# Top-k bit vector moved into a PSUM bank shared with projection transposes, and the last output quarter's layernorm tail reordered with merged stores

A Trainium2 kernel in Tile, reviewed for correctness before it was run.

## The reference

~~~python
import math
import jax, jax.numpy as jnp
from jax import lax
import numpy as np
D_MODEL = 1024
BATCH = 1
SEQ = 1024
DEPTH = 1
DEC_BATCH = 1
DEC_SEQ = 32
PAST_LEN = 128
CHUNK = 64
D_MIX = D_MODEL
CONV_DIM = D_MIX // 2
CONV_WIDTH = 3
N_HEADS = 8
HEAD_DIM = (D_MIX - CONV_DIM) // N_HEADS
N_KV_HEADS = 2
GROUP = N_HEADS // N_KV_HEADS
N_IDX_HEADS = 8
IDX_DIM = 64
TOPK_MAX = 256
N_BUCKETS = 32
REL_MAX_DIST = 128
D_FF = 4 * D_MODEL
Q_BLOCK = 128
ALPHA = (2 * DEPTH) ** 0.25
BETA = (8 * DEPTH) ** -0.25
LN_EPS = 1e-5
NEG = -1e30
SPLIT_SIZES = (CONV_DIM, CONV_DIM, CONV_DIM, N_HEADS * HEAD_DIM, N_KV_HEADS * HEAD_DIM,
               N_KV_HEADS * HEAD_DIM, N_IDX_HEADS * IDX_DIM, IDX_DIM, N_IDX_HEADS)
D_IN_PROJ = sum(SPLIT_SIZES)
kernel_name = "hybrid_conv_dsa_streaming_step"
def _split_points():
    pts, acc = [], 0
    for s in SPLIT_SIZES[:-1]:
        acc += s
        pts.append(acc)
    return pts
def _layernorm(x, g, b):
    xf = x.astype(jnp.float32)
    mu = jnp.mean(xf, axis=-1, keepdims=True)
    xc = xf - mu
    var = jnp.mean(xc * xc, axis=-1, keepdims=True)
    y = xc * lax.rsqrt(var + LN_EPS) * g.astype(jnp.float32) + b.astype(jnp.float32)
    return y.astype(x.dtype)
def _t5_bucket(rel):
    nb = N_BUCKETS // 2
    ret = (rel > 0).astype(jnp.int32) * nb
    n = jnp.abs(rel)
    max_exact = nb // 2
    nf = jnp.maximum(n, 1).astype(jnp.float32)
    large = max_exact + (jnp.log(nf / max_exact) / math.log(REL_MAX_DIST / max_exact)
                         * (nb - max_exact)).astype(jnp.int32)
    large = jnp.minimum(large, nb - 1)
    return ret + jnp.where(n < max_exact, n, large)
def _gather_rows(a, idx):
    return jax.vmap(lambda ab, ib: ab[ib])(a, idx)
def _sparse_attend(q, qi, wi, k, v, ki, q_pos, k_top, rel_bias):
    Bn, T = q.shape[0], q.shape[1]
    L = k.shape[1]
    f32 = jnp.float32
    s = jnp.einsum('btnd,bld->btnl', qi.astype(f32), ki.astype(f32)) * (IDX_DIM ** -0.5)
    score = jnp.einsum('btnl,btn->btl', jax.nn.relu(s), wi.astype(f32))
    limit = jnp.minimum((q_pos // CHUNK + 1) * CHUNK, L)
    admissible = jnp.arange(L, dtype=jnp.int32)[None, :] < limit[:, None]
    score = jnp.where(admissible[None], score, -jnp.inf)
    _, idx = lax.top_k(score, k_top)
    valid = idx < limit[None, :, None]
    k_sel = _gather_rows(k, idx).astype(f32)
    v_sel = _gather_rows(v, idx).astype(f32)
    qg = q.reshape(Bn, T, N_KV_HEADS, GROUP, HEAD_DIM).astype(f32)
    logits = jnp.einsum('btgrd,btkgd->btgrk', qg, k_sel) * (HEAD_DIM ** -0.5)
    bucket = _t5_bucket(idx - q_pos[None, :, None])
    bias = rel_bias.astype(f32)[bucket]
    bias = bias.reshape(Bn, T, k_top, N_KV_HEADS, GROUP).transpose(0, 1, 3, 4, 2)
    logits = jnp.where(valid[:, :, None, None, :], logits + bias, NEG)
    p = jax.nn.softmax(logits, axis=-1)
    out = jnp.einsum('btgrk,btkgd->btgrd', p, v_sel)
    return out.reshape(Bn, T, N_HEADS * HEAD_DIM).astype(q.dtype)
def _attention(q, qi, wi, k, v, ki, q_pos, k_top, rel_bias):
    Bn, T = q.shape[0], q.shape[1]
    if T > Q_BLOCK and T % Q_BLOCK == 0:
        nb = T // Q_BLOCK
        def blk(a):
            return jnp.swapaxes(a.reshape((Bn, nb, Q_BLOCK) + a.shape[2:]), 0, 1)
        xs = (blk(q), blk(qi), blk(wi), q_pos.reshape(nb, Q_BLOCK))
        out = lax.map(lambda t: _sparse_attend(t[0], t[1], t[2], k, v, ki, t[3], k_top, rel_bias), xs)
        return jnp.swapaxes(out, 0, 1).reshape(Bn, T, N_HEADS * HEAD_DIM)
    return _sparse_attend(q, qi, wi, k, v, ki, q_pos, k_top, rel_bias)
def _layer(x, conv_prev, k_past, v_past, ki_past, pos0,
           w_in, conv_w, w_o, ln1_g, ln1_b, w_ff1, w_ff2, ln2_g, ln2_b, rel_bias):
    Bn, T, _ = x.shape
    proj = x @ w_in
    gb, gc, h, q, k, v, qi, ki, wi = jnp.split(proj, _split_points(), axis=-1)
    u = gc * h
    u_pad = jnp.concatenate([conv_prev.astype(u.dtype), u], axis=1)
    y = conv_w[0] * u_pad[:, 0:T]
    for j in range(1, CONV_WIDTH):
        y = y + conv_w[j] * u_pad[:, j:j + T]
    conv_out = gb * y
    new_conv = u_pad[:, -(CONV_WIDTH - 1):]
    q = q.reshape(Bn, T, N_HEADS, HEAD_DIM)
    k = k.reshape(Bn, T, N_KV_HEADS, HEAD_DIM)
    v = v.reshape(Bn, T, N_KV_HEADS, HEAD_DIM)
    qi = qi.reshape(Bn, T, N_IDX_HEADS, IDX_DIM)
    wi = wi * (N_IDX_HEADS ** -0.5)
    k_all = jnp.concatenate([k_past.astype(k.dtype), k], axis=1)
    v_all = jnp.concatenate([v_past.astype(v.dtype), v], axis=1)
    ki_all = jnp.concatenate([ki_past.astype(ki.dtype), ki], axis=1)
    L = k_all.shape[1]
    k_top = min(TOPK_MAX, L // 4)
    q_pos = pos0 + jnp.arange(T, dtype=jnp.int32)
    attn = _attention(q, qi, wi, k_all, v_all, ki_all, q_pos, k_top, rel_bias)
    mix = jnp.concatenate([conv_out, attn], axis=-1) @ w_o
    x = _layernorm(ALPHA * x + mix, ln1_g, ln1_b)
    hid = jax.nn.relu(x @ w_ff1)
    ff = (hid * hid) @ w_ff2
    x = _layernorm(ALPHA * x + ff, ln2_g, ln2_b)
    return x, k, v, ki, new_conv
def setup_inputs(seed: int = 0) -> dict:
    key = jax.random.key(seed)
    ks = jax.random.split(key, 20)
    f32 = jnp.float32
    nrm = lambda k, shape, s: jax.random.normal(k, shape, f32) * s
    return {
        "x_prompt": nrm(ks[0], (BATCH, SEQ, D_MODEL), 1.0),
        "x_sample": nrm(ks[1], (DEC_BATCH, DEC_SEQ, D_MODEL), 1.0),
        "cache_k": nrm(ks[2], (DEPTH, DEC_BATCH, PAST_LEN, N_KV_HEADS, HEAD_DIM), 1.0),
        "cache_v": nrm(ks[3], (DEPTH, DEC_BATCH, PAST_LEN, N_KV_HEADS, HEAD_DIM), 1.0),
        "cache_kidx": nrm(ks[4], (DEPTH, DEC_BATCH, PAST_LEN, IDX_DIM), 1.0),
        "state_conv": nrm(ks[5], (DEPTH, DEC_BATCH, CONV_WIDTH - 1, CONV_DIM), 1.0),
        "w_in": nrm(ks[6], (DEPTH, D_MODEL, D_IN_PROJ), D_MODEL ** -0.5),
        "conv_w": nrm(ks[7], (DEPTH, CONV_WIDTH, CONV_DIM), CONV_WIDTH ** -0.5),
        "w_o": nrm(ks[8], (DEPTH, D_MIX, D_MODEL), BETA * D_MIX ** -0.5),
        "ln1_g": 1.0 + nrm(ks[9], (DEPTH, D_MODEL), 0.02),
        "ln1_b": nrm(ks[10], (DEPTH, D_MODEL), 0.02),
        "w_ff1": nrm(ks[11], (DEPTH, D_MODEL, D_FF), D_MODEL ** -0.5),
        "w_ff2": nrm(ks[12], (DEPTH, D_FF, D_MODEL), BETA * D_FF ** -0.5),
        "ln2_g": 1.0 + nrm(ks[13], (DEPTH, D_MODEL), 0.02),
        "ln2_b": nrm(ks[14], (DEPTH, D_MODEL), 0.02),
        "rel_bias": nrm(ks[15], (N_BUCKETS, N_HEADS), 0.1),
    }
def reference(x_prompt, x_sample, cache_k, cache_v, cache_kidx, state_conv,
              w_in, conv_w, w_o, ln1_g, ln1_b, w_ff1, w_ff2, ln2_g, ln2_b, rel_bias):
    hp, hs = x_prompt, x_sample
    Bp = x_prompt.shape[0]
    pk, pv, pki, pc, sk, sv, ski, sc = [], [], [], [], [], [], [], []
    for l in range(DEPTH):
        lw = (w_in[l], conv_w[l], w_o[l], ln1_g[l], ln1_b[l], w_ff1[l], w_ff2[l], ln2_g[l], ln2_b[l], rel_bias)
        zero_conv = jnp.zeros((Bp, CONV_WIDTH - 1, CONV_DIM), hp.dtype)
        empty_kv = jnp.zeros((Bp, 0, N_KV_HEADS, HEAD_DIM), hp.dtype)
        empty_ki = jnp.zeros((Bp, 0, IDX_DIM), hp.dtype)
        hp, k_n, v_n, ki_n, c_n = _layer(hp, zero_conv, empty_kv, empty_kv, empty_ki, 0, *lw)
        pk.append(k_n); pv.append(v_n); pki.append(ki_n); pc.append(c_n)
        hs, k_n, v_n, ki_n, c_n = _layer(hs, state_conv[l], cache_k[l], cache_v[l], cache_kidx[l], PAST_LEN, *lw)
        sk.append(k_n); sv.append(v_n); ski.append(ki_n); sc.append(c_n)
    return (hp, hs, jnp.stack(pk), jnp.stack(pv), jnp.stack(pki), jnp.stack(pc),
            jnp.stack(sk), jnp.stack(sv), jnp.stack(ski), jnp.stack(sc))
_drawn_inputs = setup_inputs
def setup_inputs(seed=0):
    import zlib
    import numpy as np
    out = dict(_drawn_inputs(seed))
    spreads = {}
    factors = {'ln1_g': 2.73, 'ln1_b': 2.764, 'ln2_g': 2.748, 'ln2_b': 2.873, 'rel_bias': 8.0}
    for name, (base, spread) in spreads.items():
        noise = np.random.default_rng([zlib.crc32(name.encode()), seed]).standard_normal(out[name].shape)
        drawn = base * np.exp(spread * noise) if base else spread * noise
        out[name] = __import__('jax').numpy.asarray(drawn.astype(out[name].dtype))
    for name, factor in factors.items():
        out[name] = (out[name] * factor).astype(out[name].dtype)
    return out
~~~

## The kernel before

This version passed the check below.

Parts that the change does not touch are left out, as marked.

~~~python
import math
from contextlib import ExitStack
import numpy as np
import concourse.bass as bass
import concourse.tile as tile
from concourse import mybir
from concourse._compat import with_exitstack
F32 = mybir.dt.float32
F32R = mybir.dt.float32r
BF16 = mybir.dt.bfloat16
I32 = mybir.dt.int32
AF = mybir.ActivationFunctionType
OP = mybir.AluOpType
PSUM = bass.MemoryType.PSUM
DRAM = bass.MemoryType.DRAM
T, TP, TS, D = 1056, 1024, 32, 1024
KALL = 1184
CHUNKS = [(0, 384), (384, 384), (768, 288)]
H, Q = 528, 264
QUARTERS = [(792, Q), (528, Q), (264, Q), (0, Q)]
CLASSIC = (14, 30, 15, 31)
PAIRS = [(0, 1, 2, 3, 4), (5, 6, 7, 8, 9), (10, 11, 12, 13)]
IDX_CHUNKS = [(256, 384), (640, 416)]
Q_LO = 256
ALPHA = 2.0 ** 0.25
EPS = 1e-5
TB = 3
SB = 6
LB = 6
PB = 3
MMB, QKB, TRB, PVB = 1, 2, 3, 1
WB, RB = 3, 2
WB2, RB2, XR = 6, 3, 4
NEGP = -(2.0 ** 100)
LOWEST = -(2.0 ** 126)
BIG = 2.0 ** 127
KP = 160
PLAN = (
# ... lines 39 to 48 left out
MID = tuple("w00 w01 w02 x20 w03 w04 l10 l11 l12 x10 w05 w06 w07 l00 f00 f10 f01 l01 f11 f02 l02 f12 x00 tt "
# ... lines 50 to 52 left out
E = mybir.EngineType
ORDERED = {E.DVE, E.Activation, E.Pool, E.PE, E.SP}
def f32(ap):
    return ap.bitcast(F32)
@with_exitstack
def hybrid_layer(ctx, tc, xT, win, wkw, wo, w1, w2, ckT, cv, ckiT, scT, cw, lnp, rb, cst, oh,
                 yT, kT_o, vT_o, kiT_o, pc_o, sc_o):
    nc = tc.nc
    V, S, G, PE = nc.vector, nc.scalar, nc.gpsimd, nc.tensor
    consts = ctx.enter_context(tc.tile_pool(name="consts", bufs=1))
    dram = ctx.enter_context(tc.tile_pool(name="dram", bufs=1, space=DRAM))
    big = ctx.enter_context(tc.tile_pool(name="big", bufs=1))
    area = big.tile([128, 8 * T], F32R, name="area")
    small = ctx.enter_context(tc.tile_pool(name="small", bufs=3))
    early = ExitStack()
    wp = early.enter_context(tc.tile_pool(name="wp", side="right", bufs=WB))
    scr = early.enter_context(tc.tile_pool(name="scr", side="right", bufs=1))
    def new_whl():
        return wp.tile([128, 2, 512], F32R, name="whl")
    def new_wraw():
        return wp.tile([128, 512], F32, name="wraw", bufs=RB)
    phase1 = ExitStack()
    ph = phase1.enter_context(tc.tile_pool(name="ph", bufs=1))
    proj_phase = ExitStack()
    pa = proj_phase.enter_context(tc.tile_pool(name="pa", bufs=1))
    psum = proj_phase.enter_context(tc.tile_pool(name="psum", bufs=1, space=PSUM))
    def mm_ps():
        return psum.tile([128, 512], F32, name="mm", bufs=3)
    def qk_ps():
        return psum.tile([128, 512], F32, name="qk", bufs=4)
    def tr_ps():
        return psum.tile([128, 512], F32, name="tr", bufs=1)
    def split(raw, hi, lo, lo_eng=None, hi_eng=None):
        if hi_eng is None:
            S.activation(hi, raw, AF.Copy)
        else:
            hi_eng.tensor_copy(hi, raw)
        (lo_eng or G).tensor_tensor(lo, raw, f32(hi), op=OP.subtract)
    def load_w(src, K, M):
        his, los = [], []
        for k0 in range(0, K, 4):
            hl = new_whl()
            hi, lo = hl[:, 0, :4 * M], hl[:, 1, :4 * M]
            raw = new_wraw()[:, :4 * M]
            nc.sync.dma_start(raw, src[:, k0 * M:(k0 + 4) * M])
            split(raw, hi, lo)
            for k in range(4):
                his.append(hi[:, k * M:(k + 1) * M])
                los.append(lo[:, k * M:(k + 1) * M])
        return his, los
    def dense(ps, wh, wl, xh, xl, cols):
        K = len(xh)
        for k in range(K):
            a, b = xh[k][:, cols], xl[k][:, cols]
            PE.matmul(ps, wh[k], a, start=(k == 0), stop=False)
            PE.matmul(ps, wh[k], b, start=False, stop=False)
            PE.matmul(ps, wl[k], a, start=False, stop=(k == K - 1))
    def part(o, i, n):
        return area[:, o + i * n:o + i * n + n]
    def tmp(shape, name, dt=F32, bufs=TB):
        n = int(np.prod(shape[1:]))
        t = pa.tile([128, 1200], dt, name=name, tag="t", bufs=bufs)
# ... lines 115 to 118 left out
    def stg(shape, name, dt=F32):
        n = int(np.prod(shape[1:]))
        t = pa.tile([128, 384], dt, name=name, tag="g", bufs=SB)
# ... lines 122 to 125 left out
    def slot(shape, name, dt=F32R):
        n = int(np.prod(shape[1:]))
        t = pa.tile([128, T], dt, name=name, tag="s", bufs=8)
# ... lines 129 to 134 left out
    xt = [big.tile([128, 2, T], F32R, name=f"xh{i}", tag=f"big{i}") for i in range(4)]
# ... lines 136 to 139 left out
    def load_x(k, m, c0, n):
        raw = slot([128, m, n], "xraw", F32)
        nc.sync.dma_start(raw, xsrc[:, k:k + m, c0:c0 + n])
        split(raw, xt[k // 2][:, k % 2:k % 2 + m, c0:c0 + n], xl2[:, k:k + m, c0:c0 + n], lo_eng=V)
    for k in range(2):
# ... lines 145 to 148 left out
    cs = consts.tile([128, 384], F32, name="cs")
    nc.sync.dma_start(cs, cst)
    ident, anti, ones = cs[:, 0:128], cs[:, 128:256], cs[:, 256:384]
    lnw = consts.tile([128, 4, 8], F32, name="lnw")
    nc.scalar.dma_start(lnw, lnp)
    cwt = consts.tile([128, 4, 3], F32, name="cwt")
    nc.scalar.dma_start(cwt, cw)
    eps = consts.tile([128, 1], F32, name="eps")
    V.memset(eps, EPS)
    antir = consts.tile([128, 128], F32R, name="antir")
    S.activation(antir, anti, AF.Copy)
    for c0, n in CHUNKS[1:]:
        for k in range(0, 8, 2):
            load_x(k, 2, c0, n)
    def proj(src, M, chunks, evac, w=None):
        wh, wl = w or load_w(src, 8, M)
        for c0, n in chunks:
# ... lines 166 to 173 left out
    ckr = small.tile([64, 128], F32, name="ckr", bufs=1)
    nc.scalar.dma_start(ckr, ckiT)
    wi = consts.tile([128, 9, 8], F32, name="wi")
    def evac_kw(ps, c0, n):
        raw = stg([72, n], "kw_raw")
        V.tensor_copy(raw, ps[:72, :n])
        nc.sync.dma_start(kiT_o[:, c0:c0 + n], raw[:64])
        for t in range(max(2, c0 // 128), (c0 + n + 127) // 128):
            R = 128 if t < 8 else 32
            o = t * 128 - c0
            wt = tr_ps()
            PE.transpose(wt[:R, :8], raw[64:72, o:o + R], ident[64:72, 64:72])
            V.tensor_scalar(wi[:R, t, :], wt[:R, :8], float(np.float32(8 ** -0.5)), None, op0=OP.mult)
        for o, m, kc in key_col(c0, n):
            for p in (0, 64):
                S.activation(kih[p:p + 64, kc:kc + m], ps[:64, o:o + m], AF.Copy)
            V.tensor_tensor(kil[0:64, kc:kc + m], ps[:64, o:o + m], f32(kih[0:64, kc:kc + m]), op=OP.subtract)
            V.tensor_copy(kil[64:128, kc:kc + m], f32(kil[0:64, kc:kc + m]))
    for p in (0, 64):
        S.activation(kih[p:p + 64, 0:128], ckr, AF.Copy)
    V.tensor_tensor(kil[0:64, 0:128], ckr, f32(kih[0:64, 0:128]), op=OP.subtract)
    V.tensor_copy(kil[64:128, 0:128], f32(kil[0:64, 0:128]))
    proj(None, 72, CHUNKS, evac_kw, wk)
    def stack_evac(ps, n, even, odd):
        S.activation(even[0:64], ps[0:64, :n], AF.Copy, scale=0.125)
        S.activation(odd[64:128], ps[64:128, :n], AF.Copy, scale=0.125)
        V.scalar_tensor_tensor(even[64:128], ps[0:64, :n], 0.125, f32(even[0:64]), op0=OP.mult, op1=OP.subtract)
        V.scalar_tensor_tensor(odd[0:64], ps[64:128, :n], 0.125, f32(odd[64:128]), op0=OP.mult, op1=OP.subtract)
    qi = [slot([128, T - Q_LO], f"qi{h}") for h in range(8)]
    def index_queries(chunk):
# ... lines 204 to 212 left out
    def scores(t):
        R, N, k0 = (128, (t + 1) * 128, KP) if t < 8 else (32, 160, 0)
        s = ph.tile([128, N], F32, name=f"s{t}")
        score[t] = s[:R]
        for c, n in key_chunks(N):
            w = max(n, 256)
            for h in range(8):
# ... lines 220 to 225 left out
                if h == 0:
                    V.tensor_scalar(s[:R, c:c + n], ps[:R, :n], w_h, None, op0=OP.mult)
                else:
                    V.scalar_tensor_tensor(s[:R, c:c + n], ps[:R, :n], w_h, s[:R, c:c + n], op0=OP.mult, op1=OP.add)
# ... lines 230 to 235 left out
    rbt = small.tile([32, 8], F32, name="rbt", bufs=1)
# ... lines 237 to 241 left out
    far = small.tile([8, 1], F32, name="far", bufs=1)
    V.tensor_copy(far, ps[:8, 0:1])
    vb = stg([8, 384], "vb")
    V.tensor_scalar(vb, ps[:8, :384], far, None, op0=OP.subtract)
    vd = dram.tile([8, 384], F32, name="vd")
    nc.sync.dma_start(vd, vb)
    kh = [ph.tile([128, KALL], F32R, name=f"kh{g}") for g in range(2)]
    kl = [ph.tile([128, KALL], F32R, name=f"kl{g}") for g in range(2)]
    def key_split(src, kc, m):
        for g in range(2):
            a, b = slice(64 * g, 64 * g + 64), slice(64 - 64 * g, 128 - 64 * g)
            for p in (a, b):
                S.activation(kh[g][p, kc:kc + m], src[a], AF.Copy)
            V.tensor_tensor(kl[g][a, kc:kc + m], src[a], f32(kh[g][a, kc:kc + m]), op=OP.subtract)
            V.tensor_copy(kl[g][b, kc:kc + m], f32(kl[g][a, kc:kc + m]))
    ckr2 = stg([128, 128], "ckr2")
    nc.scalar.dma_start(ckr2, ckT)
    key_split(ckr2, 0, 128)
    def evac_k(ps, c0, n):
        raw = stg([128, n], "k_raw")
        S.activation(raw, ps[:, :n], AF.Copy)
        nc.sync.dma_start(kT_o[:, c0:c0 + n], raw)
        for o, m, kc in key_col(c0, n):
            key_split(ps[:, o:o + m], kc, m)
    proj(win[4], 128, CHUNKS, evac_k)
    vv = ph.tile([128, 10, 256], F32R, name="vv")
    def v_split(src, i, R):
        v3 = src.rearrange("p (g d) -> p g d", g=2)
        hi = vv[:R, i].rearrange("p (g d) -> p g d", g=4)[:, 0:4:3, :]
        S.activation(hi, v3, AF.Copy)
        V.tensor_tensor(vv[:R, i, 64:192].rearrange("p (g d) -> p g d", g=2), v3, f32(hi), op=OP.subtract)
    def evac_v(ps, c0, n):
        raw = stg([128, n], "v_raw")
        S.activation(raw, ps[:, :n], AF.Copy)
        nc.sync.dma_start(vT_o[:, c0:c0 + n], raw)
        for o in range(0, n, 128):
            R = min(128, n - o)
# ... lines 279 to 320 left out
    qd = dram.tile([8, 128, T], F32R, name="qd")
    for j in range(4):
        def evac_q(ps, c0, n, j=j):
            qe, qo = stg([128, n], "qe", F32R), stg([128, n], "qo", F32R)
            stack_evac(ps, n, qe, qo)
            nc.sync.dma_start(f32(qd[2 * j, :, c0:c0 + n]), f32(qe))
            nc.sync.dma_start(f32(qd[2 * j + 1, :, c0:c0 + n]), f32(qo))
        proj(win[18 + j], 128, CHUNKS, evac_q)
    conv0_h, conv0_l = [part(0, i, 384) for i in range(4)], [part(1536, i, 384) for i in range(4)]
    for i in range(4):
        G.tensor_copy(conv0_h[i], f32(conv_h[i][:, :384]))
        G.tensor_copy(conv0_l[i], f32(conv_l[i][:, :384]))
    z = [big.tile([128, 2, T], F32, name=f"z{i}", tag=f"big{i}") for i in range(4)]
    def w_o_conv(d, w, ch, cl, cols, chunk, xr):
        c0, n = chunk
        ps = mm_ps()
        dense(ps[:, :n], *w, ch, cl, cols)
        nc.scalar.dma_start(xr, xT[d * 128:d * 128 + 128, c0:c0 + n])
        V.scalar_tensor_tensor(z[d // 2][:, d % 2, c0:c0 + n], xr, ALPHA, ps[:, :n], op0=OP.mult, op1=OP.add)
    for d in range(8):
        w = load_w(wo[d][:, 0:512], 4, 128)
        for c0, n in CHUNKS[1:]:
            w_o_conv(d, w, conv_h, conv_l, slice(c0, c0 + n), (c0, n), stg([128, n], "xr"))
    def topk(ts, on_act):
        nb = len(ts)
        cand = small.tile([128, nb], I32, name="cand")
        cnt = small.tile([128, nb], F32, name="cnt")
        v = small.tile([128, nb], I32, name="v")
        dims = [(score[t], score[t].shape[0], score[t].shape[1], 256 if t < 8 else 40) for t in ts]
        V.memset(cnt, 0.0)
        def junk(R, N):
            return scr.tile([128, 768], F32, name="junka" if on_act else "junk").bitcast(BF16)[:R, :N]
        def scratch(R, n, name):
            return scr.tile([128, 768], F32, name=name)[:R, :n]
        for b in range(31, -1, -1):
            for i, (s, R, N, k) in enumerate(dims):
                c = 0.0 if b == 31 else f32(cand[:R, i:i + 1])
                if on_act:
                    S.activation(junk(R, N), s, AF.Sign, bias=c, scale=-1.0, accum_out=cnt[:R, i:i + 1])
                else:
                    V.tensor_scalar(junk(R, N), s, c, -float(k), op0=OP.is_ge, op1=OP.add, accum_out=cnt[:R, i:i + 1])
            w = -1.0 if b == 31 else float(1 << b)
            for i in (range(nb) if on_act else [slice(None)]):
                vi, ci, ni = (a[:, i:i + 1] if on_act else a for a in (v, cand, cnt))
                if on_act:
                    V.tensor_scalar(vi, ni, float(dims[i][2] - 2 * dims[i][3]), w, op0=OP.is_gt, op1=OP.mult)
                else:
                    V.tensor_scalar(vi, ni, 0.0, w, op0=OP.is_lt, op1=OP.mult)
                if b == 31:
                    V.tensor_scalar(ci, vi, 0x40000000, None, op0=OP.bitwise_xor)
                elif b and on_act:
                    V.tensor_scalar(ci, ci, vi, 1 << (b - 1), op0=OP.bitwise_xor, op1=OP.bitwise_xor)
                elif b:
                    V.scalar_tensor_tensor(ci, vi, 1 << (b - 1), ci, op0=OP.bitwise_xor, op1=OP.bitwise_xor)
                else:
                    V.tensor_tensor(ci, vi, ci, op=OP.bitwise_xor)
        if on_act:
            up = small.tile([128, 2, nb], F32, name="up", bufs=1)
# ... lines 379 to 388 left out
            x = small.tile([128, nb], I32, name="x", bufs=1)
            V.tensor_tensor(x, cand, up[:, 0].bitcast(I32), op=OP.bitwise_xor)
            V.tensor_tensor(x, x, v, op=OP.bitwise_and)
            V.tensor_tensor(cand, x, cand, op=OP.bitwise_xor)
        for i, (s, R, N, k) in enumerate(dims):
            th = f32(cand[:R, i:i + 1])
            V.tensor_scalar(junk(R, N), s, th, -float(k), op0=OP.is_gt, op1=OP.add, accum_out=cnt[:R, i:i + 1])
            lim = small.tile([128, 1], F32, name="lim", bufs=1)
            V.tensor_scalar(lim[:R], cnt[:R, i:i + 1], -NEGP, None, op0=OP.mult)
            prev = 0.0
            for c, n in key_chunks(N):
# ... lines 400 to 403 left out
                if c + n < N:
                    carry = small.tile([128, 1], F32, name="carry", bufs=1)
# ... lines 406 to 413 left out
    pb = phase1.enter_context(tc.tile_pool(name="pb", reuse_waits="tile", bufs=1))
    psums = ExitStack()
    psum_m = psums.enter_context(tc.tile_pool(name="psum_m", reuse_waits="tile", bufs=MMB, space=PSUM))
    psum_b = phase1.enter_context(tc.tile_pool(name="psum_b", reuse_waits="tile", bufs=1, space=PSUM))
    def mm_ps():
        return psum_m.tile([128, 512], F32, name="mm_b")
    def st_ps():
        return psum_m.tile([128, 512], F32, name="st_b", bufs=1)
    def qk_ps():
        return psum_b.tile([128, 512], F32, name="qk_b", bufs=QKB)
    def tr_ps():
        return psum_b.tile([128, 512], F32, name="tr_b", bufs=TRB)
    qs_, ao_, done = {}, {}, {}
    def load_q(t, g):
        R = 128 if t < 8 else 32
        qs_[t, g] = pb.tile([128, 4, R], F32R, name="q", bufs=3)
        G.dma_start(qs_[t, g], qd[4 * g:4 * g + 4, :, t * 128:t * 128 + R].rearrange("h p t -> p h t"))
    def pv_ps():
        return psum_b.tile([128, 512], F32, name="pv_b", bufs=PVB)
    hh, hl = [], []
    for g in range(2):
        hh.append(pb.tile([128, 4, 256], F32R, name=f"hh{g}"))
        hl.append(pb.tile([128, 4, 256], F32R, name=f"hl{g}"))
        hr = pb.tile([128, 4, 256], F32, name="hr", tag="pt", bufs=PB)
        va = vd[4 * g:4 * g + 4, :]
        nc.sync.dma_start(hr, bass.AP(tensor=va.tensor, offset=va.offset, ap=[[1, 128], [384, 4], [1, 256]]))
        split(hr, hh[g], hl[g])
        if g == 0:
            load_q(7, 0)
    edge = consts.tile([128, 256], F32, name="edge")
# ... lines 444 to 450 left out
    def att_softmax(t, g2):
# ... lines 452 to 459 left out
        mn = small.tile([128, 2, 2], F32, name="mn")
        ls = []
        for i in range(2):
            L = pb.tile([128, 1024], F32, name="L", tag="L", bufs=LB)[:R, :N]
# ... lines 464 to 479 left out
        sm = small.tile([128, 2], F32, name="sm")
        for h in range(2):
            S.activation(ls[h], ls[h], AF.Exp, bias=mn[:R, h, len(chunks) - 1:len(chunks)], scale=-1.0,
                         accum_out=sm[:R, h:h + 1])
        rs = small.tile([128, 2], F32, name="rs")
        V.reciprocal(rs[:R], sm[:R])
        G.tensor_scalar(ls[0], ls[0], rs[:R, 0:1], None, op0=OP.mult)
        S.activation(ls[1], ls[1], AF.Copy, scale=rs[:R, 1:2])
        return ls
    def att_values(t, g2, ls):
        R = 128 if t < 8 else 32
        kts = list(range(t + 1)) if t < 8 else [8, 9]
        g, q0 = g2 // 2, t * 128
        if g2 == 0:
            ao_[t] = pb.tile([128, 4, 128], F32, name="ao")
        ao = ao_[t]
        pv = pv_ps()
        for i0 in range(0, len(kts), 2):
            pair = kts[i0:i0 + 2]
            ps = tr_ps()
            for i, kt in enumerate(pair):
                K = 128 if kt < 9 else 32
# ... lines 502 to 504 left out
            pt = pb.tile([128, 2, 512], F32R, name="pt", tag="pt", bufs=PB)
            for i, K, w in ([(0, 128, 2 * R * len(pair))] if t < 8 else [(0, 128, 2 * R), (1, 32, 2 * R)]):
# ... lines 507 to 510 left out
                S.activation(pt[:K, 0, o], ps[:K, o], AF.Copy)
                V.tensor_tensor(pt[:K, 1, o], ps[:K, o], f32(pt[:K, 0, o]), op=OP.subtract)
            for i, kt in enumerate(pair):
                K = 128 if kt < 9 else 32
# ... lines 515 to 526 left out
        if g2 > 1:
            ch = CHUNKS[min(t // 3, 2)]
            k, c = slice(j, j + 2), slice(q0 - ch[0], q0 - ch[0] + R)
            split(ao[:, k, :R], at_part(ch, 0)[:, k, c], at_part(ch, 1)[:, k, c], lo_eng=V if t == 0 else G)
    def w_o_attn(d, c0, n, w=None):
        wh, wl = w or load_w(wo[d][:, 512:1024], 4, 128)
        ps = mm_ps()
# ... lines 534 to 537 left out
    def wide(name, n):
        return scr.tile([128, 768], F32, name=name).rearrange("p (a b) -> p a b", a=2)[:, :, :n]
    def ln_mean(c0, n, add_eng):
        cols = slice(c0, c0 + n)
        s1 = wide("junk", n)
        for i in range(1, 4):
            add_eng.tensor_tensor(s1, z[0][:, :, cols] if i == 1 else s1, z[i][:, :, cols], op=OP.add)
        mean = st_ps()
        for a in range(2):
            PE.matmul(mean[:, :n], ones, s1[:, a], start=(a == 0), stop=(a == 1))
        return mean
    def centred(c0, n, i, mean):
        zi = z[i][:, :, c0:c0 + n]
        V.tensor_tensor(zi, zi, mean[:, None, :n].to_broadcast([128, 2, n]), op=OP.subtract)
        sq = wide(("junka", "tie", "rank", "tie")[i], n)
        S.activation(sq, zi, AF.Square)
        return sq
    def ln_var(c0, n, add_eng, mean):
        s2 = centred(c0, n, 0, mean)
        for i in range(1, 4):
            add_eng.tensor_tensor(s2, s2, centred(c0, n, i, mean), op=OP.add)
# ... lines 559 to 562 left out
    def total(ps, d, a):
        PE.matmul(ps, ones, a, start=(d == 0), stop=(d == 7))
    def ln_var_pe(c0, n, mean):
        var = st_ps()
        for i in range(4):
# ... lines 568 to 571 left out
    def ln_scale(c0, n, var):
        rstd = scr.tile([128, 384], F32, name="rstd")
# ... lines 574 to 578 left out
    def conv_job(d):
        w = load_w(wo[d][:, 0:512], 4, 128)
        w_o_conv(d, w, conv0_h, conv0_l, slice(0, 384), CHUNKS[0],
                 scr.tile([128, 768], F32, name="tie")[:, :384])
# ... lines 583 to 622 left out
    wp2 = ctx.enter_context(tc.tile_pool(name="wp2", reuse_waits="tile", bufs=1))
    ff = ctx.enter_context(tc.tile_pool(name="ff", reuse_waits="tile", bufs=1))
    psum2 = psums.enter_context(tc.tile_pool(name="psum2", reuse_waits="tile", bufs=6, space=PSUM))
# ... lines 626 to 632 left out
    whl_ring = Ring((wp2.tile([128, WB2 * 1024], F32R, name="whl2"), 0, WB2), n=1024)
    wraw_ring = Ring((wp2.tile([128, RB2 * 512], F32, name="wraw2"), 0, RB2), n=512)
    xraw_t = wp2.tile([128, XR * H], F32, name="xraw2")
    xraw, r_ring = Ring((xraw_t, 0, XR), n=H), Ring((xraw_t, 0, 2 * XR), n=Q)
    B = 8 * H
    def part_tile(tag, dt, name):
        return (right[0] if tag == "t3" else ff).tile([128, B], dt, name=name, tag=tag)
# ... lines 640 to 643 left out
    def mm_ps():
        return psum2.tile([128, 512], F32, name="mm2")
# ... lines 646 to 649 left out
    zd = dram.tile([8, 128, T], F32, name="zd")
    hd = dram.tile([14, 7, 128, H], F32, name="hd")
    he = dram.tile([4, 128, T], F32, name="he")
# ... lines 653 to 682 left out
    def combine_x1():
        early.close()
        rp = ctx.enter_context(tc.tile_pool(name="rp", side="right", reuse_waits="tile", bufs=1))
        right.append(rp)
        right.append(rp.tile([128, 4096], F32, name="at"))
# ... lines 688 to 690 left out
        xf["t4"] = form_part(part_tile("12", F32R, "bt4"))
        def split_sum(name, i, raw, eng):
            hi = xf[name][:, 0, 2 * i:2 * i + 2]
            S.activation(hi, raw, AF.Copy)
# ... lines 695 to 713 left out
    acc_pool = ctx.enter_context(tc.tile_pool(name="acc", reuse_waits="tile", bufs=4, space=PSUM))
    def new_acc():
        return acc_pool.tile([128, 2, 512], F32, name="acc")[:, :, :Q]
# ... lines 717 to 733 left out
    rings = [big.tile([128, 4, H], F32, name=f"ring{i}", tag=f"big{i}") for i in range(4)]
# ... lines 735 to 806 left out
    FORM = {"11": 0, "21": 1, "22": 2, "t1": 3, "t2": 4, "t3": 5, "t4": 6}
# ... lines 808 to 831 left out
    def load_z(i):
        def f():
            z.append(big.tile([128, 2, T], F32, name=f"zz{i}", tag=f"big{i}"))
# ... lines 835 to 840 left out
    def keep(accs, ci, first):
        for d in range(4):
            if ci == 0 and first:
                S.activation(halves(rings2["u"].parts[d]), accs[d], AF.Copy)
            else:
                V.tensor_tensor(halves(rings2["u"].parts[d]), accs[d], halves(rings2["u"].parts[d]), op=OP.add)
    def add_z(m, half, scaled=False):
        def f(accs):
            for d in range(4):
# ... lines 850 to 854 left out
        return f
    def fold(d, m, half, eng):
        def f():
            zs = z_half(4 * m + d, half)
            eng.tensor_tensor(zs, zs, rings2["u"].parts[d], op=OP.add)
        return f
    def ff2_chunk(ci, pairs):
# ... lines 862 to 900 left out
        def by_features(form, xn, place, post, groups, lo_eng):
            got = {p: {} for p in pairs}
            def load(p):
                def f():
                    got[p]["raw"] = hidden_raw()
                    nc.sync.dma_start(got[p]["raw"], hd[p, FORM[xn]])
                return f
            def make(p):
# ... lines 909 to 922 left out
            def step(d, cs):
                acc = []
                def mm():
                    acc.append(new_acc())
                    for c in cs:
                        cols = slice(c * Q, c * Q + Q)
                        for i, p in enumerate(pairs):
                            wh, wl = (a[:, d * 128:d * 128 + 128] for a in got[p]["w"])
                            xhi, xlo = (a[:, cols] for a in got[p]["x"])
                            three(acc[0][:, c], wh, wl, xhi, xlo, i == 0, i == len(pairs) - 1)
                return Step(mm=[mm], post=[lambda: post(d, acc[0], cs)])
# ... lines 934 to 960 left out
        P6 = product(["21", "22"] if ends else [], form_s2, "b", "t2", lambda a: keep(a, ci, False))
        P7 = product([] if ends else ["21"], lambda p: add_w(A["11", p], A["21", p], OP.subtract), "c", "t3", add_z(1, 1, ci == 0))
        P4 = product([] if ends else ["22"], lambda p: A["22", p], "C", "t4", add_z(1, 0, ci == 0))
        if ends:
            P5 = by_features(lambda p: n1[p], "t1", place5, post5, [(p,) for p in pairs], lambda i: V)
            P3 = by_features(lambda p: add_w(A["12", p], n2[p], OP.subtract), "22", place3, post3, [pairs[:1], pairs[1:2], pairs[2:]],
                             lambda i: G if i % 2 else V)
            return P1, P2, P6, P7, P4, P5, P3
        P5 = product([], lambda p: n1[p], "d", "t1", add_z(1, 1))
        P3 = product([], lambda p: add_w(A["12", p], n2[p], OP.subtract), "D", "22", add_z(0, 1, ci == 0))
        return P1, P2, P6, P7, P4, P5, P3
    def run(steps, ahead, ahead_load):
# ... lines 973 to 985 left out
    def classic_x(e, half):
        got = []
        def load():
            got.append(ring2("ln").parts[e])
            nc.sync.dma_start(got[0], he[e, :, half * H:half * H + H])
        def prep():
            hi, lo = (area[:, i * H:i * H + H] for i in (4 * e + 2 * half, 4 * e + 2 * half + 1))
# ... lines 993 to 996 left out
    def classic_w(e, m):
        got = []
        def load():
            got.append(ring2("ln").parts[e][:, :512])
            nc.sync.dma_start(got[0], w2[CLASSIC[e], :, m * 512:m * 512 + 512])
        def prep():
            if not ew_parts:
# ... lines 1004 to 1008 left out
    def classic(d, half, c, ps):
        cols = slice(c * Q, c * Q + Q)
        o = d % 4 * 128
        for e in range(4):
            wh, wl = ew[e, d // 4]
            xhi, xlo = eh[e, half]
            three(ps, wh[:, o:o + 128], wl[:, o:o + 128], xhi[:, cols], xlo[:, cols], e == 0, e == 3)
    def unit(tag):
        return ring2("ln").parts[("s1", "s2", "sqa", "sqb", "rstd").index(tag)].rearrange("p (a b) -> p a b", a=2)
    def small_sum(pairs):
        ps = new_acc()[:, 0]
        for i, (a, b) in enumerate(pairs):
            PE.matmul(ps, a, b, start=(i == 0), stop=(i == len(pairs) - 1))
        return ps
    def scaled(c0, n, rstd, parts, eng):
        for i in parts:
            zi = z[i][:, :, c0:c0 + n]
            eng.tensor_tensor(zi, zi, rstd[:, None].to_broadcast([128, 2, n]), op=OP.mult)
    def out(c0, n, parts):
        for j in [2 * i + a for i in parts for a in range(2)]:
            zj = z[j // 2][:, j % 2, c0:c0 + n]
            S.activation(zj, zj, AF.Identity, scale=lnw[:, 2, j:j + 1], bias=lnw[:, 3, j:j + 1])
            nc.sync.dma_start(yT[j * 128:j * 128 + 128, c0:c0 + n], zj)
    def ln2_parts(c0, n, eng):
        cols = slice(c0, c0 + n)
        got = {}
        def total(i):
            def f():
                got["s1"] = unit("s1")
                G.tensor_tensor(got["s1"], z[0][:, :, cols] if i == 1 else got["s1"], z[i][:, :, cols], op=OP.add)
            return f
        def centre():
            mean = small_sum([(ones, got["s1"][:, a]) for a in range(2)])
            got["s2"] = unit("s2")
            for i in range(4):
                zi = z[i][:, :, cols]
                V.tensor_tensor(zi, zi, mean[:, None].to_broadcast([128, 2, n]), op=OP.subtract)
                if i == 0:
                    S.activation(got["s2"], zi, AF.Square)
                else:
                    sq = unit("sqa" if i % 2 else "sqb")
                    S.activation(sq, zi, AF.Square)
                    G.tensor_tensor(got["s2"], got["s2"], sq, op=OP.add)
        def root():
            var = small_sum([(ones, got["s2"][:, a]) for a in range(2)])
            got["rstd"] = unit("rstd")[:, 0]
            S.activation(got["rstd"], var, AF.Sqrt, bias=eps)
            V.reciprocal(got["rstd"], got["rstd"])
        return [total(1), total(2), total(3), centre, root, lambda: scaled(c0, n, got["rstd"], range(2), eng),
                lambda: scaled(c0, n, got["rstd"], range(2, 4), eng)] + [lambda i=i: out(c0, n, (i,)) for i in range(4)]
    def plain_step(q, d):
        got = []
# ... lines 1061 to 1070 left out
    def last_quarter(qs, M3):
        c0, n = H + Q, Q
        cols = slice(c0, c0 + n)
        got = {}
        steps = plain(3)
        def ztile(d):
            return z[d // 2][:, d % 2, cols]
        def offset():
            mid = small_sum([(ones, z[2][:, a, cols]) for a in range(2)])
            got["off"] = n2_ring.parts[0][:, :Q]
            S.activation(got["off"], mid, AF.Copy, scale=-4.0)
        def centre(i):
            zi = z[i][:, :, cols]
            V.tensor_tensor(zi, zi, got["off"][:, None].to_broadcast([128, 2, n]), op=OP.add)
        def square(d):
            sq = got[d] = n2_ring.parts[1 + d % 4][:, :Q]
            if d == 0:
                got["sums"] = unit("s1")
            sums = got["sums"]
            S.activation(sums[:, 1] if d == 0 else sq, ztile(d), AF.Square)
            if 0 < d < 4:
                V.tensor_tensor(sums[:, 0], ztile(0) if d == 1 else sums[:, 0], ztile(d), op=OP.add)
                V.tensor_tensor(sums[:, 1], sums[:, 1], sq, op=OP.add)
        def total(d):
            if d == 3:
                got["stats"] = new_acc()
            for i, a in enumerate((got["sums"][:, 0], got["sums"][:, 1]) if d == 3 else (ztile(d), got[d])):
                PE.matmul(got["stats"][:, i], ones, a, start=(d == 3), stop=(d == 7))
        def end():
            mean, var = got["stats"][:, 0], got["stats"][:, 1]
            mean2 = unit("s2")[:, 0]
            S.activation(mean2, mean, AF.Square)
            pair = unit("rstd")
            mean1, rstd = pair[:, 0], pair[:, 1]
            V.tensor_tensor(mean2, var, mean2, op=OP.subtract)
            S.activation(mean1, mean, AF.Copy)
            S.activation(rstd, mean2, AF.Sqrt, bias=eps)
            for i in (0, 2, 3, 1):
                zi = z[i][:, :, cols]
                e, m = (V, mean) if i < 2 else (G, mean1)
                e.tensor_tensor(zi, zi, m[:, None].to_broadcast([128, 2, n]), op=OP.subtract)
                if i == 0:
                    V.reciprocal(rstd, rstd)
            for f in last_out:
                f()
            for i in range(4):
                scaled(c0, n, rstd, (i,), V)
                zi = z[i][:, :, cols]
                for a in range(2):
                    j = 2 * i + a
                    g, b = lnw[:, 2, j:j + 1], lnw[:, 3, j:j + 1]
                    if i < 3:
                        S.activation(zi[:, a], zi[:, a], AF.Identity, scale=g, bias=b)
                    else:
                        V.tensor_scalar(zi[:, a], zi[:, a], g, b, op0=OP.mult, op1=OP.add)
                    nc.sync.dma_start(yT[j * 128:j * 128 + 128, c0:c0 + n], zi[:, a])
        for f, st in ((offset, qs[2][6]), (lambda: centre(2), qs[2][7]), (lambda: centre(3), M3[1][0]),
                      (lambda: centre(0), M3[1][1]), (lambda: centre(1), M3[1][3])):
            st.post.append(f)
        for d in range(8):
            steps[d].post.append(lambda d=d: square(d))
        for d in range(3, 8):
            steps[min(d + 1, 7)].post.append(lambda d=d: total(d))
        steps[7].post.append(end)
        return steps
    steps = [st for p in range(14) for st in ff1_steps(p)]
    n = len(steps)
    for ci, pairs in enumerate(PAIRS):
        P1, P2, P6, P7, P4, P5, P3 = ff2_chunk(ci, pairs)
        if ci < len(PAIRS) - 1:
            steps += P1 + P2 + P7 + P4 + P6 + P5 + P3
        else:
            steps += P1 + P2 + P6 + P7 + P4
    for i in range(4):
        steps[n + (-1, 0, 8, 9)[i]].load.append(load_z(i))
    for j in range(8):
        load, prep = classic_x(j % 4, j // 4)
        steps[n + 36 + 4 * j].load.append(load)
        steps[n + 36 + 4 * j].prep.append(prep)
    for j in range(4):
        d = (j + 3) % 4
        P4[j].post[:0] = [fold(d, 1, 0, V)]
    qs = [plain(0), plain(1), plain(2)]
# ... lines 1154 to 1172 left out
    for f, st in zip(prep3, (M5[3], M3[0][0], M3[0][1])):
        st.prep.append(f)
    for q, eng, when in ((0, G, (qs[1][2], qs[1][7], M5[3], M3[0][0], M3[0][0], M3[0][1], M3[0][2], M3[0][3])),
                         (1, V, (M3[0][1], qs[2][3], qs[2][4], qs[2][6], qs[2][6], qs[2][7], M3[1][0], M3[1][1])),
                         (2, V, (M3[1][1], qs[3][3], qs[3][4], qs[3][5], qs[3][5], qs[3][6], None, None))):
        when = (qs[q][3], qs[q][5], qs[q][7]) + when
        for f, st in zip(ln2_parts(q * Q, Q, eng), when):
            if st is None:
                last_out.append(f)
            else:
# ... lines 1183 to 1185 left out
def _consts():
# ... lines 1187 to 1193 left out
    bucket = np.where(rel > 0, 16, 0) + np.where(n < 8, n, large)
    oh = (np.arange(32)[:, None] == bucket[None, :]).astype(np.float32)
    return cst, oh
def _tiles(w, cols):
    k = w.shape[0] // 128
    return w[:, cols].reshape(k, 128, -1).transpose(1, 0, 2).reshape(128, -1)
def _layout(i):
    w = i["w_in"][0]
# ... lines 1202 to 1205 left out
    wo = i["w_o"][0]
    rows = list(range(512))
    for j in range(4):
        rows += list(range(512 + 64 * j, 576 + 64 * j)) + list(range(768 + 64 * j, 832 + 64 * j))
    wo = wo[rows]
    w1, w2 = i["w_ff1"][0], i["w_ff2"][0]
    cst, oh = _consts()
# ... lines 1213 to 1229 left out
_OUTS = [(D, T), (128, T), (128, T), (64, T), (128, 4, 2), (128, 4, 2)]
def kernel(**inputs):
# ... lines 1232 to 1235 left out
    for name, a in _layout({k: np.asarray(v) for k, v in inputs.items()}).items():
        a = np.ascontiguousarray(a)
        arrays[f"in_{name}_dram"] = a
        args.append(nc.dram_tensor(f"in_{name}_dram", a.shape, mybir.dt.from_np(a.dtype), kind="ExternalInput").ap())
    for i, shape in enumerate(_OUTS):
        args.append(nc.dram_tensor(f"out_{i}_dram", shape, F32, kind="ExternalOutput").ap())
    with tile.TileContext(nc, schedule_with_timeline_sim=True) as tc:
        hybrid_layer(tc, *args)
    r = _run(nc, [arrays], core_ids=[0])
    yT, kT, vT, kiT, pc, sc = (np.asarray(r.results[0][f"out_{i}_dram"]) for i in range(len(_OUTS)))
    def rows(a):
        return np.ascontiguousarray(a.T)
    def conv(a):
        return np.ascontiguousarray(a.transpose(2, 1, 0).reshape(1, 1, 2, 512))
    y, k, v, ki = rows(yT), rows(kT), rows(vT), rows(kiT)
    return (y[:TP].reshape(1, TP, D), y[TP:].reshape(1, TS, D),
            k[:TP].reshape(1, 1, TP, 2, 64), v[:TP].reshape(1, 1, TP, 2, 64), ki[:TP].reshape(1, 1, TP, 64), conv(pc),
            k[TP:].reshape(1, 1, TS, 2, 64), v[TP:].reshape(1, 1, TS, 2, 64), ki[TP:].reshape(1, 1, TS, 64), conv(sc))
~~~

## The change

The Vector-engine threshold search keeps its per-bit decision vector `v` in spare PSUM columns. To make room, the one transpose bank of the projection phase becomes a single long-lived tile: `tr_ps` hands out its first 384 columns and `v` takes the next `nb`. In the final quarter's layernorm, the square root is issued earlier, the reciprocal is written over the variance in PSUM, and centring is interleaved with it. Each feature pair is then stored with one DMA instead of two.

~~~diff
--- before.py
+++ after.py
@@ -79,10 +79,11 @@
     def mm_ps():
         return psum.tile([128, 512], F32, name="mm", bufs=3)
     def qk_ps():
         return psum.tile([128, 512], F32, name="qk", bufs=4)
+    tr_bank = psum.tile([128, 512], F32, name="tr", bufs=1)
     def tr_ps():
-        return psum.tile([128, 512], F32, name="tr", bufs=1)
+        return tr_bank[:, :384]
     def split(raw, hi, lo, lo_eng=None, hi_eng=None):
         if hi_eng is None:
             S.activation(hi, raw, AF.Copy)
         else:
@@ -344,9 +345,9 @@
     def topk(ts, on_act):
         nb = len(ts)
         cand = small.tile([128, nb], I32, name="cand")
         cnt = small.tile([128, nb], F32, name="cnt")
-        v = small.tile([128, nb], I32, name="v")
+        v = small.tile([128, nb], I32, name="v") if on_act else tr_bank[:, 384:384 + nb].bitcast(I32)
         dims = [(score[t], score[t].shape[0], score[t].shape[1], 256 if t < 8 else 40) for t in ts]
         V.memset(cnt, 0.0)
         def junk(R, N):
             return scr.tile([128, 768], F32, name="junka" if on_act else "junk").bitcast(BF16)[:R, :N]
@@ -1102,29 +1103,33 @@
             S.activation(mean2, mean, AF.Square)
             pair = unit("rstd")
             mean1, rstd = pair[:, 0], pair[:, 1]
             V.tensor_tensor(mean2, var, mean2, op=OP.subtract)
+            S.activation(rstd, mean2, AF.Sqrt, bias=eps)
+            def centred(i, eng, m):
+                zi = z[i][:, :, cols]
+                eng.tensor_tensor(zi, zi, m[:, None].to_broadcast([128, 2, n]), op=OP.subtract)
+            centred(0, V, mean)
             S.activation(mean1, mean, AF.Copy)
-            S.activation(rstd, mean2, AF.Sqrt, bias=eps)
-            for i in (0, 2, 3, 1):
-                zi = z[i][:, :, cols]
-                e, m = (V, mean) if i < 2 else (G, mean1)
-                e.tensor_tensor(zi, zi, m[:, None].to_broadcast([128, 2, n]), op=OP.subtract)
-                if i == 0:
-                    V.reciprocal(rstd, rstd)
+            V.reciprocal(var, rstd)
+            centred(1, V, mean)
+            for i in (2, 3):
+                centred(i, G, mean1)
             for f in last_out:
                 f()
+            rows = yT.rearrange("(i a p) t -> i p a t", i=4, a=2)
             for i in range(4):
-                scaled(c0, n, rstd, (i,), V)
+                scaled(c0, n, var, (i,), V)
                 zi = z[i][:, :, cols]
                 for a in range(2):
                     j = 2 * i + a
                     g, b = lnw[:, 2, j:j + 1], lnw[:, 3, j:j + 1]
                     if i < 3:
                         S.activation(zi[:, a], zi[:, a], AF.Identity, scale=g, bias=b)
                     else:
                         V.tensor_scalar(zi[:, a], zi[:, a], g, b, op0=OP.mult, op1=OP.add)
-                    nc.sync.dma_start(yT[j * 128:j * 128 + 128, c0:c0 + n], zi[:, a])
+            for i in (0, 1, 3, 2):
+                nc.sync.dma_start(rows[i, :, :, cols], z[i][:, :, cols])
         for f, st in ((offset, qs[2][6]), (lambda: centre(2), qs[2][7]), (lambda: centre(3), M3[1][0]),
                       (lambda: centre(0), M3[1][1]), (lambda: centre(1), M3[1][3])):
             st.post.append(f)
         for d in range(8):
~~~

## The check

The check is the build for the chip, then a run in the instruction-level simulator with its race detector on. The run must end, and the outputs must be finite and agree with the reference within bounds. The ways it can end:

A. it passes
B. a data race: two accesses to the same memory (SBUF, PSUM or DRAM) that nothing orders, a PSUM bank conflict among them
C. a semaphore race: a wait that different increments can meet, or an increment or clear that is not ordered with a wait and can change what the wait sees
D. deadlock or hang: instructions wait on each other for ever, whether the build finds the cycle, the simulator stops, or the run times out
E. NaN or inf turns up in an output or on the way
F. wrong values: finite, but they differ from the reference by more than the check allows
G. a read of memory that was never written or still holds another tile's data, or an access out of bounds
H. the build refuses the kernel: no space, an operand or instruction that the hardware rules do not allow, or a check of the builder such as low-precision accumulation
I. the chip stops the program with an error

## The review, before the run

**Lifetime of `tr_bank`.** This is the place that deserves the least trust.
- `psum` belongs to `proj_phase` and fills all eight banks (mm 3, qk 4, tr 1). The later pools also need eight (`mm_b` 1, `st_b` 1, `qk_b` 2, `tr_b` 3, `pv_b` 1). So `proj_phase` must close before `psum_m` opens, in the lines left out after the `carry` tile.
- The Vector search's `topk` call should come before that close, or `v` would sit in a released bank. The call sites are not shown. Borrowing columns of a full bank only makes sense while `psum` is still open, so the order is probably right.
- A later tile on that bank then waits for the Vector search to end. The search needs only scores, `small` and `scr`, and nothing from the attention phase, so no cycle arises. The cost is time.

**Sharing the bank.**
- The visible and likely users of `tr_ps` (`wi` transposes, value transposes, the 384-wide bias product) are emitted before `topk`. The name is rebound to `psum_b` afterwards.
- All accesses now belong to one tile, and Tile orders same-bank pairs within a tensor. The first write of `v` therefore follows every PE write and every ACT or DVE read of columns 0–383.
- Previously each `tr_ps()` waited for its predecessor's release (`bufs=1`). Now WAR and WAW tracking gives the same order.
- No PE write falls between a write and a read of `v`. A transpose's `first_mm` would in any case clear bits, not data (Trainium skill, PSUM page).
- Width: 384 + `nb` stays far below 512, since at most seven score tiles exist. The visible uses need 8 and 384 columns. A hidden caller wider than 384 would break.

**Operand rules for `v`.**
- It is int32, and the skill's PSUM page allows 4-byte VectorE writes.
- `V.scalar_tensor_tensor(ci, vi, 1 << (b - 1), ci, ...)` and `V.tensor_tensor(ci, vi, ci, ...)` each take one PSUM input and one SBUF input. This respects the skill's limit of one PSUM tensor input.
- No GpSimd instruction or DMA touches `v`. The ACT search keeps its SBUF tile, and the block that uses `up` and `x` is under `on_act`.
- `cnt` is memset over 128 partitions, so every `vi` lane is written before it is read. Bit values and conversions are unchanged.
- If several Vector searches share the columns, tile tracking serialises them.

**Layernorm tail.**
- `mean` and `var` are separate banks of a `[128, 2, 512]` accumulator. `V.tensor_tensor(mean2, var, mean2, ...)` reads `var` before `V.reciprocal(var, rstd)` overwrites it, on the same engine. PE has finished with `stop=(d == 7)`.
- `scaled(c0, n, var, (i,), V)` reads one PSUM operand by broadcast, the form already used with `mean`. It runs on V, and G gets only `mean1` in SBUF.
- ACT and V both read `mean`, as before the change, and Tile orders them.
- Each `z[i]` is centred exactly once (0, 1, then 2, 3) before it is scaled.
- `stats` lives longer, but the functions left in `last_out` are stores for features 2 and 3 of quarter 2, which need no accumulator. Four slots suffice.
- The inner `centred` shadows the outer helper only inside `end`.

**Stores.**
- `rows` maps `(i a p)` to row 256i + 128a + p, which equals 128j + p for j = 2i + a.
- Both sides are `[128, 2, 264]`, and the order `(0, 1, 3, 2)` covers every pair once.
- Each DMA depends on both halves of its `z[i]`. The columns are disjoint from the other quarters.

**Numerics.** The values are the same; only places and order differ.

Chances: A 0.83, B 0.03, C 0.01, D 0.03, E 0.01, F 0.02, G 0.03, H 0.04, I 0.00.
Forecast: A

## The result

The version passed the check. It also gave the right result on a Trainium2 chip.

## Which parts matter

Each of these was run through the same check:

- the change without its part at lines 348 to 348 (from `v = small.tile([128, nb], I32, name="v")`) of the kernel before: passed the check
- the change without its part at lines 1126 to 1126 (from `nc.sync.dma_start(yT[j * 128:j * 128 + 128, c0:c0 + n], zi[:, a])`) of the kernel before: passed the check

## Why

The version passed the check and gave the right result on a Trainium2 chip. Two runs with one part left out also passed. One left out the part at `v = small.tile([128, nb], I32, name="v")`, the other the part at the `yT` store inside the loop. Neither part is therefore needed for correctness, and neither breaks it. The rest of the explanation is read from the code.

**The shared transpose bank.** Before the change each `tr_ps()` call took a new tile of one tag with `bufs=1`, so a transpose waited for the release of the tile before it. Now `tr_bank` is one tile, `return tr_bank[:, :384]` hands out part of it, and `v` takes `tr_bank[:, 384:384 + nb]`. Tile serialises accesses of two engines to one bank within one tensor; two TensorE instructions get queue order only. PE transposes, their readers and the search's writes of `v` are thus ordered by tracking instead of by slot release. The columns do not meet: 384 plus at most seven score tiles is below 512. The one visible use of `tr_ps` takes 8 columns; the bias product `ps[:8, :384]` would also fit, but the line that allots its `ps` is left out. Had `tr_ps` kept all 512 columns, a full-width write placed between a write and a read of `v` would have overwritten it.

**Operands of the search.** `V.scalar_tensor_tensor(ci, vi, 1 << (b - 1), ci, ...)` and `V.tensor_tensor(ci, vi, ci, op=OP.bitwise_xor)` read `vi` from PSUM and `ci` from SBUF. The Trainium skill's page on PSUM allows VectorE one tensor input from PSUM and says that a second one reads as zeros without an error. Moving `cand` into the bank as well would have broken this rule. The dtype of `v` is int32, a legal 4-byte PSUM write. Every column is written by `V.tensor_scalar(vi, ni, 0.0, w, ...)` before it is read.

**The reciprocal over `var`.** The order on V is `V.tensor_tensor(mean2, var, mean2, op=OP.subtract)` and then `V.reciprocal(var, rstd)`, with the ACT square root of `mean2` between them as a true dependency. The mean square that `var` holds is therefore consumed before its place is reused. Overwriting `var` before the subtraction would have destroyed the mean square.

`scaled(c0, n, var, (i,), V)` has one PSUM operand and runs on V. Passing G there would have put a PSUM operand on GpSimd, which cannot reach PSUM. For the same reason `centred(i, G, mean1)` uses the SBUF copy, and `S.activation(mean1, mean, AF.Copy)` stands before it.

**Accumulator life.** `got["stats"]` is now held until the last `scaled`, longer than before. The functions left in `last_out` are `out` for parts 2 and 3 of quarter 2. They call `S.activation` and a DMA and take no accumulator, so nothing later in `end` waits for that slot.

**Stores.** `rows` sends index `(i, a, p)` to row 256i + 128a + p, which is `j * 128 + p` for `j = 2 * i + a`. The SBUF side keeps partitions in dim 0. The order `(0, 1, 3, 2)` names each pair once, and each store depends on both halves of its tile.

**Not settled.** The calls of `topk`, the close of `proj_phase` and some callers of `tr_ps` stand in left-out lines. That they fit follows from the pass, not from reading. No run shown isolates the `var` reuse or the new order of centring. Whether any of this is faster is not run.

## On a chip

The version also gave the right result on a Trainium2 chip. By the skill's PSUM page, a second PSUM input reads as zeros with no error, and two engines in one bank and quadrant at once raise an error; the code avoids the first by its operands and leaves the second to Tile's ordering. How many chip runs stand behind the report is not shown.

## The review in hindsight

The forecast was right. The step that decided it was treating `tr_bank` as one tracked tile, then checking two things: that columns 0–383 and 384 onward stay apart, and that each search instruction has one PSUM tensor input.

Two statements were loose. "PE has finished with `stop=(d == 7)`" gives a flag as the reason for an ordering. The skill's PSUM page says that the last-matmul flag has no observable effect on the chip. What orders V's read of `var` after PE is Tile's tracking of the same tile. The review also called the entries in `last_out` "stores"; each is two activations on `z`, each followed by a store. Its conclusion that they need no accumulator stands.

The remaining doubt, whether `topk` is called before the bank is released, rested on lines left out and was marked as such.

## What to carry to other kernels

When a small work array moves into a PSUM bank, check at least these things: columns disjoint from the bank's other users, a 4-byte dtype for what is written, at most one PSUM tensor input per VectorE instruction, no GpSimd or DMA access, an order between different engines that use the same bank and quadrant, and a pool that stays open until the last use. When rotating tiles become one long-lived tile under Tile, the slot wait goes away and same-tensor tracking has to give the order, so confirm that every user goes through that one tile. When a result is written over an earlier value, find the last read of the old value and show that it comes first.
